# A change to a kernel

A Trainium2 kernel in Tile for eight cores. Each change is traced through the code before it is run; then its result is given, and at the end why.

## The inputs

From the reference program:

~~~python
D_MODEL = 1024
BATCH = 1
SEQ = 2048
DEPTH = 2
GRID_W = 64
CTX_LEN = 256
N_MIXERS = 3
NORM_EPS = 1e-6
A_WIDTH = 2 * D_MODEL
A_CHUNK = 128
A_GROUPS = 8
B_WIDTH = 2 * D_MODEL
B_WINDOWS = (2, 4, 8, 16)
B_GROUP_W = B_WIDTH // len(B_WINDOWS)
C_HEAD_DIM = 64
C_Q_HEADS = D_MODEL // C_HEAD_DIM
C_KV_HEADS = C_Q_HEADS // 4
C_GROUP = C_Q_HEADS // C_KV_HEADS
C_QW = C_Q_HEADS * C_HEAD_DIM
C_KVW = C_KV_HEADS * C_HEAD_DIM
C_WINDOW = 128
C_BLOCK = 128
ROPE_THETA = 10000.0
kernel_name = 'hybrid_gmlp_pool_swa_prefix_dit'
_first_inputs = setup_float32
_narrow_inputs = setup_float32
~~~

The reference program's inputs, by name, type and shape, before any split over the cores:

~~~text
x: bfloat16 [1, 2048, 1024]
c: bfloat16 [1, 1024]
ctx: bfloat16 [1, 256, 1024]
c_ctx: bfloat16 [1024]
ada_w: bfloat16 [2, 1024, 3072]
ada_b: bfloat16 [2, 3072]
norm_g: bfloat16 [2, 1024]
final_g: bfloat16 [1024]
gmlp_w_in: bfloat16 [1, 1024, 6144]
gmlp_vnorm_g: bfloat16 [1, 2048]
gmlp_vnorm_b: bfloat16 [1, 2048]
gmlp_w_s: bfloat16 [1, 8, 128, 128]
gmlp_b_s: bfloat16 [1, 8, 128]
gmlp_w_out: bfloat16 [1, 2048, 1024]
pool_w_in: bfloat16 [1, 1024, 4096]
pool_w_grp: bfloat16 [1, 4, 512, 512]
pool_scale: bfloat16 [1, 2048]
pool_w_out: bfloat16 [1, 2048, 1024]
attn_w_in: bfloat16 [0, 1024, 2560]
attn_sink: bfloat16 [0, 16]
attn_w_out: bfloat16 [0, 1024, 1024]
~~~

## The kernel

This version passes the check below.

~~~python
import ml_dtypes
import numpy as np
import concourse.bass as bass
import concourse.tile as tile
from concourse import mybir
from concourse.libnrt import ArmIdentity
from concourse.kernels.custom_comms.operand import get_peer_info
BF = mybir.dt.bfloat16
F32 = mybir.dt.float32
ACT = mybir.ActivationFunctionType
ALU = mybir.AluOpType
ENG = mybir.EngineType
ALL8 = ("core_a", "core_b", "hbm")
EPS = 1e-6
WINDOWS = (2, 4, 8, 16)
SEQ = 2048
RING = 7
T = 256
D = 1024
W2 = 2048
WARM = 30
def input_shard_spec():
    return {
        "x": (None, ALL8, None),
        "c": (None, ALL8),
        "ada_w": (None, ALL8, None),
    }
def _tables():
    tab = np.zeros((8, 128, 80), np.float32)
    for r in range(8):
        for g, w in enumerate(WINDOWS):
            for e in range(16):
                t = r * T + (e if e < 8 else T - 16 + e)
                cnt = min(t + w // 2, SEQ) - max(t - w // 2, 0)
                tab[r, :, g * 16 + e] = w / cnt
        for e in range(8):
            if r > 0:
                tab[r, (r - 1) * 16 + 8 + e, 64 + e] = 1.0
            if r < 7:
                tab[r, (r + 1) * 16 + e, 72 + e] = 1.0
    eye = np.eye(128, dtype=np.float32)
    s2 = np.array([[float(r % 16 == q) for q in range(16)] for r in range(128)], np.float32)
    return tab, np.concatenate([eye, s2], axis=1).astype(ml_dtypes.bfloat16)
def kernel(tc, ins, outs):
    nc = tc.nc
    out = outs[0]
    groups = [list(range(8))]
    edge_np, const_np = _tables()
    edge_dram = nc.inline_tensor(edge_np, name="edge_table")
    const_dram = nc.inline_tensor(const_np, name="const_table")
    pid = nc.partition_id()
    def after(inst, dep, why):
        tc.add_manual_dep(
            inst.ins, dep.ins.name,
            mybir.DependencyInfo(mybir.DependencyClass.Sync, mybir.DependencyReason.DATA), reason=why,
        )
    with (
        tc.sbuf_pool(name="const", bufs=1) as cp,
        tc.sbuf_pool(name="work", bufs=2) as sp,
        tc.sbuf_pool(name="wts", bufs=RING) as wp,
        tc.sbuf_pool(name="big", bufs=1) as vp,
        tc.psum_pool(name="psum", bufs=6) as pp,
        tc.psum_pool(name="psmall", bufs=2) as ps,
    ):
        c_col = cp.tile([128, 1], BF, name="c_col")
        nc.scalar.dma_start(c_col[:], ins["c"][:, :].rearrange("o p -> p o"), allow_slow_non_contiguous=True)
        ktab = cp.tile([128, 144], BF, name="ktab")
        eye_b = ktab[:, 0:128]
        s16 = ktab[:, 128:144]
        nc.scalar.dma_start(ktab[:], const_dram[:, :])
        ada0 = wp.tile([128, 2048], BF, name="ada0", tag="w")
        for h in range(2):
            nc.sync.dma_start(ada0[:, h * 1024 : (h + 1) * 1024], ins["ada_w"][0, :, h * 1024 : (h + 1) * 1024])
        x_sb = cp.tile([128, 2, D], BF, name="x_sb", tag="XH")
        for c in range(2):
            nc.sync.dma_start(x_sb[:, c, :], ins["x"][0, c * 128 : (c + 1) * 128, :])
        prow = cp.tile([112, 128], BF, name="prow")
        nc.sync.dma_start(prow[48:96, :], ins["ada_b"][:, :].rearrange("l (k p) -> (l k) p", p=128))
        nc.sync.dma_start(prow[0:16, :], ins["norm_g"][:, :].rearrange("l (k p) -> (l k) p", p=128))
        nc.sync.dma_start(prow[16:32, :], ins["gmlp_vnorm_g"][0].rearrange("(k p) -> k p", p=128))
        nc.sync.dma_start(prow[32:48, :], ins["pool_scale"][0].rearrange("(k p) -> k p", p=128))
        nc.sync.dma_start(prow[96:112, :], ins["gmlp_vnorm_b"][0].rearrange("(k p) -> k p", p=128))
        ones_b = cp.tile([128, 128], BF, name="ones_b")
        nc.vector.memset(ones_b[:], 1.0)
        condz = cp.tile([128, 256], BF, name="condz")
        nc.vector.memset(condz[:], 0.0)
        neg_half = cp.tile([128, 8], F32, name="neg_half")
        nc.vector.memset(neg_half[:], -0.5)
        warm = cp.tile([128, 1], F32, name="warm")
        nc.vector.memset(warm[:], 0.0)
        nc.scalar.activation(warm[:], warm[:], ACT.Gelu_apprx_tanh)
        def rsqrt_mean(dst, src, n, scale):
            nc.vector.tensor_scalar(dst, src, scale, EPS, ALU.mult, ALU.add)
            nc.gpsimd.tensor_tensor(dst, dst, neg_half[:, 0:n], ALU.pow)
        def wload(src, n=1):
            t = wp.tile([128, 8, 512], BF, name="wchunk", tag="w")
            s = src.rearrange("(k p) n -> p k n", p=128)
            nc.sync.dma_start(t[:], s)
            return t
        def wload_rows(src, gate):
            t = wp.tile([128, 4, 1024], BF, name="wchunk_r", tag="w")
            after(nc.sync.dma_start(t[:], src.rearrange("(k p) n -> p k n", p=128)), gate, "behind an exchange")
            return t
        w_in = ins["gmlp_w_in"][0]
        wv = vp.tile([128, 4, 8, 512], BF, name="wv", tag="W4")
        gvt = cp.tile([128, 2, W2], BF, name="gvt", tag="YP")
        gv = [gvt[:, c, :] for c in range(2)]
        vst = [sp.tile([128, 4, 6], F32, name=f"vst{c}", tag=f"vst{c}", bufs=1) for c in range(2)]
        def v_out(j, c, pv):
            nc.scalar.activation(gv[c][:, j * 512 : (j + 1) * 512], pv[:], ACT.Gelu_apprx_tanh)
            nc.vector.bn_stats(vst[c][:, j, :], gv[c][:, j * 512 : (j + 1) * 512])
        with tc.manual_schedule(engines={ENG.PE, ENG.Activation, ENG.DVE}):
            pwarm = ps.tile([128, 128], F32, name="pwarm", tag="s")
            def keep_warm(n):
                for i in range(n):
                    nc.tensor.matmul(pwarm[:], ones_b[:], ones_b[:], start=True, stop=True)
            keep_warm(WARM)
            c_th = cp.tile([128, 1], F32, name="c_th")
            nc.scalar.activation(c_th[:], c_col[:], ACT.Tanh, scale=0.5)
            cond = cp.tile([128, 1], F32, name="cond")
            nc.vector.scalar_tensor_tensor(cond[:], c_th[:], 1.0, c_col[:], ALU.add, ALU.mult)
            nc.vector.tensor_scalar(condz[:, 0:256:17], ones_b[:, 0:16], cond[:], 0.5, ALU.mult, ALU.mult)
            all1 = cp.tile([128, 128], BF, name="all1")
            all2 = cp.tile([128, 256], BF, name="all2")
            pa = ps.tile([16, 128], F32, name="pa", tag="s")
            for q in range(16):
                nc.tensor.matmul(pa[:], condz[:, q * 16 : (q + 1) * 16], ada0[:, q * 128 : (q + 1) * 128], start=(q == 0), stop=(q == 15))
            arow = cp.tile([16, 128], BF, name="arow")
            ssq = cp.tile([128, 2, 2], F32, name="ssq")
            rstd0 = cp.tile([128, 2], F32, name="rstd0")
            junks = cp.tile([128, 2, D], BF, name="junks", tag="XA")
            def squares(c):
                nc.scalar.activation(junks[:, c, 0:512], x_sb[:, c, 0:512], ACT.Square, accum_out=ssq[:, c, 0:1])
                nc.vector.scalar_tensor_tensor(
                    junks[:, c, 512:D], x_sb[:, c, 512:D], 1.0, x_sb[:, c, 512:D], ALU.mult, ALU.mult, accum_out=ssq[:, c, 1:2]
                )
            squares(0)
            acopy = nc.scalar.copy(arow[:], pa[:])
            with tc.collective(replica_groups=groups, shared_outs=[all1[:], all2[:]], sems=1) as cc:
                inc = cc.remote_dma_broadcast_einops(all1[:], arow[:], remote_sem=cc.sems[0], repeat="R p f -> S (R p) f")
                cc.wait_inc(cc.sems[0], inc, acquire=[all1[:]])
            def load_v(j, n=1):
                src = w_in[:, 2048 + j * 512 : 2048 + (j + 1) * 512].rearrange("(k p) n -> p k n", p=128)
                st = 8 // n
                for i in range(n):
                    after(
                        nc.sync.dma_start(wv[:, j, i * st : (i + 1) * st, :], src[:, i * st : (i + 1) * st, :]),
                        acopy, "behind an exchange",
                    )
            load_v(0, 4)
            wsr = cp.tile([128, 8, 128], BF, name="wsr")
            after(nc.sync.dma_start(wsr[:], ins["gmlp_w_s"][0].rearrange("g p q -> p g q")), acopy, "behind an exchange")
            load_v(1)
            bs_bc = cp.tile([128, 1024], BF, name="bs_bc")
            after(
                nc.sync.dma_start(bs_bc[:], ins["gmlp_b_s"][0].rearrange("(o g) p -> o (g p)", o=1).broadcast_to([128, 1024])),
                acopy, "behind an exchange",
            )
            for j in range(2, 4):
                load_v(j)
            squares(1)
            nc.vector.tensor_tensor(rstd0[:], ssq[:, :, 0], ssq[:, :, 1], ALU.add)
            rsqrt_mean(rstd0[:], rstd0[:], 2, 1.0 / D)
            xT = cp.tile([128, 8, T], BF, name="xT", tag="XT1")
            h0T = cp.tile([128, 8, T], BF, name="h0T", tag="HS")
            def transposes(right, name):
                tiles = [pp.tile([128, 2, T], F32, name=name, tag="b") for m in range(4)]
                for c in range(2):
                    for n in range(8):
                        nc.tensor.matmul(tiles[n // 2][:, n % 2, c * 128 : (c + 1) * 128], x_sb[:, c, n * 128 : (n + 1) * 128], right(c), start=True, stop=True)
                return tiles
            pcol = ps.tile([128, 112], F32, name="pcol", tag="s")
            pxr = transposes(lambda c: eye_b, "pxr")
            nc.tensor.matmul(pcol[:], prow[:], eye_b[0:112, 0:112], start=True, stop=True)
            for m in (1, 2, 3):
                nc.scalar.copy(xT[:, m * 2 : m * 2 + 2, :], pxr[m][:])
            par = cp.tile([128, 112], F32, name="par")
            nc.vector.tensor_copy(par[:], pcol[:])
            vng = par[:, 16:32]
            psc = par[:, 32:48]
            vnb = par[:, 96:112]
            idd = cp.tile([128, 2, 128], BF, name="idd")
            for c in range(2):
                nc.vector.tensor_scalar(idd[:, c, :], eye_b, rstd0[:, c : c + 1], None, ALU.mult)
            nc.vector.tensor_copy(xT[:, 0:2, :], pxr[0][:])
            pxn = transposes(lambda c: idd[:, c, :], "pxn")
            ada_col = cp.tile([128, 48], F32, name="ada_col")
            gain = cp.tile([128, 2, 8], F32, name="gain")
            pt = ps.tile([128, 16], F32, name="pt", tag="s")
            nc.tensor.matmul(pt[:], all1[:], s16, start=True, stop=True)
            nc.vector.tensor_tensor(ada_col[:, 0:16], pt[:], par[:, 48:64], ALU.add)
            nc.vector.scalar_tensor_tensor(gain[:, 0, :], ada_col[:, 8:16], 1.0, par[:, 0:8], ALU.add, ALU.mult)
            for n in range(8):
                if n // 2 % 2:
                    nc.scalar.activation(h0T[:, n, :], pxn[n // 2][:, n % 2, :], ACT.Identity, scale=gain[:, 0, n : n + 1], bias=ada_col[:, n : n + 1])
                else:
                    nc.vector.tensor_scalar(h0T[:, n, :], pxn[n // 2][:, n % 2, :], gain[:, 0, n : n + 1], ada_col[:, n : n + 1], ALU.mult, ALU.add)
            pv0 = [pp.tile([128, 512], F32, name="pv", tag="b") for c in range(2)]
            for k in (0, 2, 1, 3, 4, 6, 5, 7):
                for c in range(2):
                    nc.tensor.matmul(pv0[c][:], h0T[:, k, c * 128 : (c + 1) * 128], wv[:, 0, k, :], start=(k == 0), stop=(k == 7))
            for c in range(2):
                v_out(0, c, pv0[c])
        wsT = cp.tile([128, 8, 128], BF, name="wsT")
        sbias = cp.tile([128, 16, 128], F32, name="sbias", tag="SB")
        def spatial_weights():
            for h in range(2):
                pw = pp.tile([128, 4, 128], F32, name="pw", tag="b")
                for g in range(4):
                    nc.tensor.matmul(pw[:, g, :], wsr[:, h * 4 + g, :], eye_b, start=True, stop=True)
                nc.scalar.copy(wsT[:, h * 4 : h * 4 + 4, :], pw[:])
        def spatial_bias():
            for h in range(2):
                pr = ps.tile([128, 4, 128], F32, name="pr", tag="s")
                nc.tensor.matmul(pr[:].rearrange("p g q -> p (g q)"), ones_b[:], wsT[:, h * 4 : h * 4 + 4, :].rearrange("p g q -> p (g q)"), start=True, stop=True)
                for i in range(8):
                    ct = h * 8 + i
                    g = ct // 2
                    nc.vector.scalar_tensor_tensor(
                        sbias[:, ct, :], pr[:, g % 4, :], vnb[:, ct : ct + 1], bs_bc[:, g * 128 : (g + 1) * 128], ALU.mult, ALU.add
                    )
        vhat = cp.tile([128, 2, W2], BF, name="vhat", tag="VY")
        spatial_weights()
        for j in range(1, 4):
            for c in range(2):
                pv = pp.tile([128, 512], F32, name="pv", tag="b")
                for k in range(8):
                    nc.tensor.matmul(pv[:], h0T[:, k, c * 128 : (c + 1) * 128], wv[:, j, k, :], start=(k == 0), stop=(k == 7))
                v_out(j, c, pv)
            if j == 1:
                spatial_bias()
        for c in range(2):
            mv = sp.tile([128, 2], F32, name="mv", tag="mv", bufs=2)
            nc.vector.bn_aggr(mv[:], vst[c][:].rearrange("p a b -> p (a b)"))
            rv = sp.tile([128, 1], F32, name="rv", tag="rv", bufs=2)
            rsqrt_mean(rv[:], mv[:, 1:2], 1, 1.0)
            nc.vector.tensor_scalar(vhat[:, c, :], gv[c], mv[:, 0:1], rv[:], ALU.subtract, ALU.mult)
        yT = cp.tile([128, 16, T], BF, name="yT", tag="YP")
        with tc.manual_schedule(engines={ENG.PE}):
            for j in range(4):
                wu = wload(w_in[:, j * 512 : (j + 1) * 512])
                wg = wload(w_in[:, 4096 + j * 512 : 4096 + (j + 1) * 512])
                if j == 3:
                    acol2 = cp.tile([128, 32], BF, name="acol2")
                    nc.vector.tensor_copy(acol2[:], pa2[:])
                    pr2 = ps.tile([16, 256], F32, name="pr2", tag="s")
                    for h in range(2):
                        nc.tensor.matmul(pr2[:, h * 128 : (h + 1) * 128], acol2[:, h * 16 : (h + 1) * 16], eye_b, start=True, stop=True)
                    arow2 = cp.tile([16, 256], BF, name="arow2")
                    nc.vector.tensor_copy(arow2[:], pr2[:])
                    with tc.collective(replica_groups=groups, shared_outs=[all2[:]], sems=1) as cc:
                        inc = cc.remote_dma_broadcast_einops(all2[:], arow2[:], remote_sem=cc.sems[0], repeat="R p f -> S (R p) f")
                        cc.wait_inc(cc.sems[0], inc, acquire=[all2[:]])
                if j == 1:
                    ada1 = wp.tile([128, 4096], BF, name="ada1", tag="w")
                    nc.sync.dma_start(ada1[:, 0:1024], ins["ada_w"][0, :, 2048:3072])
                    nc.sync.dma_start(ada1[:, 1024:4096], ins["ada_w"][1, :, :])
                if j == 2:
                    pa2 = ps.tile([128, 32], F32, name="pa2", tag="s")
                    for t in range(32):
                        nc.tensor.matmul(pa2[:, t : t + 1], ada1[:, t * 128 : (t + 1) * 128], condz[:, 0:1], start=True, stop=True)
                for i in range(2):
                    pu = pp.tile([128, 2, T], F32, name="pu", tag="b")
                    pg = pp.tile([128, 2, T], F32, name="pg", tag="b")
                    for half in range(2):
                        cs = (i * 2 + half) * 128
                        for k in range(8):
                            nc.tensor.matmul(pu[:, half, :], wu[:, k, cs : cs + 128], h0T[:, k, :], start=(k == 0), stop=(k == 7))
                    for half in range(2):
                        cs = (i * 2 + half) * 128
                        for k in range(8):
                            nc.tensor.matmul(pg[:, half, :], wg[:, k, cs : cs + 128], h0T[:, k, :], start=(k == 0), stop=(k == 7))
                    gu = sp.tile([128, 2, T], BF, name="gu", tag="gu", bufs=2)
                    nc.scalar.activation(gu[:], pu[:], ACT.Gelu_apprx_tanh)
                    th = sp.tile([128, 2, T], BF, name="th", tag="th", bufs=3)
                    nc.scalar.activation(th[:], pg[:], ACT.Tanh, scale=0.5)
                    sg = sp.tile([128, 2, T], BF, name="sg", tag="sg", bufs=2)
                    nc.vector.scalar_tensor_tensor(sg[:], th[:], 1.0, pg[:], ALU.add, ALU.mult)
                    ug = sp.tile([128, 2, T], BF, name="ug", tag="ug", bufs=2)
                    nc.vector.tensor_tensor(ug[:], sg[:], gu[:], ALU.mult)
                    pq = pp.tile([128, 2, 2, 128], F32, name="pq", tag="b")
                    tt = sp.tile([128, 2, 2, 128], BF, name="tt", tag="tt", bufs=2)
                    for half in range(2):
                        ct = j * 4 + i * 2 + half
                        for c in range(2):
                            nc.tensor.matmul(pq[:, half, c, :], vhat[:, c, ct * 128 : (ct + 1) * 128], wsT[:, ct // 2, :], start=True, stop=True)
                    for half in range(2):
                        ct = j * 4 + i * 2 + half
                        nc.vector.scalar_tensor_tensor(
                            tt[:, half], pq[:, half], vng[:, ct : ct + 1],
                            sbias[:, ct, :].unsqueeze(1).broadcast_to([128, 2, 128]), ALU.mult, ALU.add,
                        )
                    ct0 = j * 4 + i * 2
                    nc.vector.tensor_tensor(
                        yT[:, ct0 : ct0 + 2, :], tt[:].rearrange("p h c t -> p h (c t)"), ug[:], ALU.mult
                    )
        pt2 = ps.tile([128, 32], F32, name="pt2", tag="s")
        for h in range(2):
            nc.tensor.matmul(pt2[:, h * 16 : (h + 1) * 16], all2[:, h * 128 : (h + 1) * 128], s16, start=True, stop=True)
        nc.vector.tensor_tensor(ada_col[:, 16:48], pt2[:], par[:, 64:96], ALU.add)
        nc.vector.scalar_tensor_tensor(gain[:, 1, :], ada_col[:, 32:40], 1.0, par[:, 8:16], ALU.add, ALU.mult)
        shift1 = ada_col[:, 24:32]
        gate0 = cp.tile([128, 8], F32, name="gate0")
        nc.vector.tensor_scalar(gate0[:], ada_col[:, 16:24], 0.5, None, ALU.mult)
        w_in1 = ins["pool_w_in"][0]
        wo = []
        for j in range(4):
            t = wp.tile([128, 16, 256], BF, name="wo", tag="w")
            nc.sync.dma_start(t[:], ins["gmlp_w_out"][0][:, j * 256 : (j + 1) * 256].rearrange("(k p) n -> p k n", p=128))
            wo.append(t)
        wpr = wp.tile([128, 2, W2], BF, name="wpr", tag="w")
        nc.gpsimd.dma_start(wpr[:, 0, :], ins["pool_w_in"][0, bass.ds(pid * 128, 128), 0:W2])
        weff_mine = wpr[:, 0, :]
        wgrp = []
        for h in range(2):
            t = wp.tile([128, 2, 4, 512], BF, name="wgrp", tag="w")
            nc.sync.dma_start(
                t[:].rearrange("p g k n -> p (g k) n"),
                ins["pool_w_grp"][0, h * 2 : h * 2 + 2].rearrange("g (k p) n -> p (g k) n", p=128),
            )
            wgrp += [t[:, 0], t[:, 1]]
        wg1 = [wload(w_in1[:, 2048 + j * 512 : 2048 + (j + 1) * 512]) for j in range(4)]
        etab = cp.tile([128, 80], F32, name="etab")
        nc.gpsimd.dma_start(etab[:], edge_dram[bass.ds(pid, 1), :, :].rearrange("o p f -> (o p) f"))
        edge = etab[:, 0:64].rearrange("p (a b) -> p a b", a=4)
        sel = cp.tile([128, 16], BF, name="sel")
        nc.vector.tensor_copy(sel[:], etab[:, 64:80])
        fg_bc = cp.tile([128, D], BF, name="fg_bc")
        nc.sync.dma_start(fg_bc[:], ins["final_g"][:].rearrange("(o n) -> o n", o=1).broadcast_to([128, D]))
        x1T = cp.tile([128, 8, T], BF, name="x1T")
        xg = cp.tile([128, 8, T], BF, name="xg", tag="XG")
        sq = cp.tile([128, 8, T], BF, name="sq", tag="HS")
        pss = ps.tile([128, 2, 8], F32, name="pss", tag="s")
        rstd1 = cp.tile([128, 2], F32, name="rstd1")
        dg = cp.tile([128, 2, 128], BF, name="dg")
        rb = cp.tile([128, T], BF, name="rb")
        hx = cp.tile([128, 8, 272], BF, name="hx")
        h1T = cp.tile([128, 8, T], BF, name="h1T", tag="XH")
        hh = cp.tile([128, 8, 16], BF, name="hh")
        hrow = cp.tile([16, D], BF, name="hrow")
        hall = cp.tile([128, D], BF, name="hall")
        hss = cp.tile([128, 1], F32, name="hss")
        gdiag = cp.tile([128, 8, 128], BF, name="gdiag", tag="GD")
        sg1 = cp.tile([128, 16, T], BF, name="sg1", tag="SB")
        weff = vp.tile([128, 8, W2], BF, name="weff", tag="W4")
        x1 = cp.tile([128, 2, D], BF, name="x1", tag="X1")
        y1T = cp.tile([128, 16, T], BF, name="y1T", tag="VY")
        g1bc = cp.tile([128, D], F32, name="g1bc")
        gain1 = gain[:, 1, :]
        def sumsq(n):
            for c in range(2):
                nc.tensor.matmul(pss[:, c, n : n + 1], sq[:, n, c * 128 : (c + 1) * 128], ones_b[:, 0:1], start=True, stop=True)
        def transpose_rows(m):
            pwt = pp.tile([128, 4, 128], F32, name="pwt", tag="b")
            for i in range(4):
                nc.tensor.matmul(pwt[:, i, :], wpr[:, 0, (m * 4 + i) * 128 : (m * 4 + i + 1) * 128], eye_b, start=True, stop=True)
            nc.scalar.copy(wpr[:, 1, m * 512 : (m + 1) * 512], pwt[:].rearrange("p a b -> p (a b)"))
        def weff_mm(g):
            pwe = pp.tile([128, 512], F32, name="pwe", tag="b")
            for k in range(4):
                nc.tensor.matmul(pwe[:], wpr[:, 1, (g * 4 + k) * 128 : (g * 4 + k + 1) * 128], wgrp[g][:, k, :], start=(k == 0), stop=(k == 3))
            return pwe
        def weff_copy(g, pwe, act):
            dst = weff_mine[:, g * 512 : (g + 1) * 512]
            if act:
                return nc.scalar.activation(dst, pwe[:], ACT.Copy, scale=1.0 / WINDOWS[g])
            return nc.vector.tensor_scalar(dst, pwe[:], 1.0 / WINDOWS[g], None, ALU.mult)
        def token_norm(m):
            nc.vector.tensor_tensor(
                hx[:, m * 2 : m * 2 + 2, 8:264], xg[:, m * 2 : m * 2 + 2, :], rb[:].unsqueeze(1).broadcast_to([128, 2, T]), ALU.mult
            )
            for n in (m * 2, m * 2 + 1):
                if n in (1, 3, 5):
                    nc.scalar.activation(h1T[:, n, :], hx[:, n, 8:264], ACT.Identity, bias=shift1[:, n : n + 1])
                else:
                    nc.vector.tensor_scalar(h1T[:, n, :], hx[:, n, 8:264], shift1[:, n : n + 1], None, ALU.add)
        def gate_pair(dt):
            pg = pp.tile([128, 2, T], F32, name="pg1", tag="b")
            for half in range(2):
                d = dt + half
                for k in range(8):
                    nc.tensor.matmul(pg[:, half, :], wg1[d // 4][:, k, (d % 4) * 128 : (d % 4 + 1) * 128], h1T[:, k, :], start=(k == 0), stop=(k == 7))
            th = sp.tile([128, 2, T], BF, name="th1", tag="th", bufs=3)
            nc.scalar.activation(th[:], pg[:], ACT.Tanh, scale=0.5)
            nc.vector.scalar_tensor_tensor(sg1[:, dt : dt + 2, :], th[:], 1.0, pg[:], ALU.add, ALU.mult)
        pyp = cp.tile([128, 2, 8, T], BF, name="pyp", tag="YP")
        pooled = [
            pyp[:, 0], pyp[:, 1],
            cp.tile([128, 8, T], BF, name="pool2", tag="XA"),
            cp.tile([128, 8, T], BF, name="pool3", tag="HS"),
        ]
        sums = [[sp.tile([128, 4, 272], BF, name=f"s{lev}{b}", tag=f"s{lev % 2}{b}", bufs=1) for b in range(2)] for lev in range(4)]
        span = [(1, 272), (2, 271), (4, 269), (8, 265)]
        def window_sum(lev, b):
            lo, hi = span[lev]
            nxt = sums[lev][b]
            if lev == 0:
                cur = hx[:, b * 4 : b * 4 + 4, :]
                nc.vector.tensor_tensor(nxt[:, :, lo:hi], cur[:, :, lo - 1 : hi - 1], cur[:, :, lo:hi], ALU.add)
            else:
                cur, sh = sums[lev - 1][b], 1 << (lev - 1)
                nc.vector.tensor_tensor(nxt[:, :, lo:hi], cur[:, :, lo - sh : hi - sh], cur[:, :, lo + sh : hi + sh], ALU.add)
        def centre(g, b):
            cur = sums[g][b]
            hw = sp.tile([128, 4, T], BF, name="hw", tag="hw", bufs=3)
            nc.scalar.mul(hw[:], hx[:, b * 4 : b * 4 + 4, 8:264], float(WINDOWS[g]))
            dst = pooled[g][:, b * 4 : b * 4 + 4, :]
            nc.vector.tensor_tensor(dst, cur[:, :, 8:264], hw[:], ALU.subtract)
            se = sp.tile([128, 4, 2, 8], BF, name="se", tag="se", bufs=2)
            for e in range(2):
                nc.vector.tensor_tensor(
                    se[:, :, e, :], cur[:, :, 8 + e * 248 : 16 + e * 248],
                    edge[:, g, e * 8 : e * 8 + 8].unsqueeze(1).broadcast_to([128, 4, 8]), ALU.mult,
                )
            for e in range(2):
                nc.vector.tensor_tensor(dst[:, :, e * 248 : e * 248 + 8], se[:, :, e, :], hw[:, :, e * 248 : e * 248 + 8], ALU.subtract)
        def mix_tile(dt):
            pm = pp.tile([128, T], F32, name="pm", tag="b")
            for k in range(8):
                nc.tensor.matmul(pm[:], weff[:, k, dt * 128 : (dt + 1) * 128], pooled[dt // 4][:, k, :], start=(k == 0), stop=(k == 7))
            nc.vector.scalar_tensor_tensor(y1T[:, dt, :], pm[:], psc[:, dt : dt + 1], sg1[:, dt, :], ALU.mult, ALU.mult)
        def x1_rows(h, c):
            px1 = pp.tile([128, 512], F32, name="px1", tag="b")
            for i in range(4):
                nc.tensor.matmul(px1[:, i * 128 : (i + 1) * 128], x1T[:, h * 4 + i, c * 128 : (c + 1) * 128], eye_b, start=True, stop=True)
            return px1
        def x1_copy(h, c, px1):
            nc.scalar.copy(x1[:, c, h * 512 : (h + 1) * 512], px1[:])
        with (
            tc.collective(replica_groups=groups, shared_outs=[hall[:], weff[:]], sems=2) as cc,
            tc.manual_schedule(engines={ENG.PE, ENG.Activation, ENG.DVE}),
        ):
            for n in range(8):
                nc.vector.tensor_scalar(gdiag[:, n, :], eye_b, ada_col[:, 40 + n : 41 + n], 0.5, ALU.mult, ALU.mult)
            for n in range(8):
                po = pp.tile([128, T], F32, name="po", tag="b")
                for k in range(16):
                    nc.tensor.matmul(po[:], wo[n // 2][:, k, (n % 2) * 128 : (n % 2 + 1) * 128], yT[:, k, :], start=(k == 0), stop=(k == 15))
                nc.vector.scalar_tensor_tensor(x1T[:, n, :], po[:], gate0[:, n : n + 1], xT[:, n, :], ALU.mult, ALU.add)
                nc.scalar.activation(sq[:, n, :], x1T[:, n, :], ACT.Square)
                nc.scalar.mul(xg[:, n, :], x1T[:, n, :], gain1[:, n : n + 1])
                if n:
                    sumsq(n - 1)
                if n in (5, 6):
                    for m in range(2):
                        transpose_rows((n - 5) * 2 + m)
            for e in range(2):
                nc.vector.tensor_copy(hh[:, :, e * 8 : e * 8 + 8], x1T[:, :, e * 248 : e * 248 + 8])
            pwe0 = weff_mm(0)
            for h in range(2):
                ph = pp.tile([16, 512], F32, name="ph", tag="b")
                for i in range(4):
                    nc.tensor.matmul(ph[:, i * 128 : (i + 1) * 128], hh[:, h * 4 + i, :], eye_b, start=True, stop=True)
                nc.scalar.copy(hrow[:, h * 512 : (h + 1) * 512], ph[:])
            inc = cc.remote_dma_broadcast_einops(hall[:], hrow[:], remote_sem=cc.sems[0], repeat="R p f -> S (R p) f")
            cc.wait_inc(cc.sems[0], inc, acquire=[hall[:]])
            sumsq(7)
            nc.vector.tensor_reduce(rstd1[:], pss[:], mybir.AxisListType.X, ALU.add)
            rsqrt_mean(rstd1[:], rstd1[:], 2, 1.0 / D)
            weff_copy(0, pwe0, True)
            pwe1 = weff_mm(1)
            weff_copy(1, pwe1, True)
            px00 = x1_rows(0, 0)
            px01 = x1_rows(0, 1)
            for c in range(2):
                nc.vector.tensor_scalar(dg[:, c, :], eye_b, rstd1[:, c : c + 1], None, ALU.mult)
            prb = ps.tile([128, T], F32, name="prb", tag="s")
            for c in range(2):
                nc.tensor.matmul(prb[:, c * 128 : (c + 1) * 128], ones_b[:], dg[:, c, :], start=True, stop=True)
            nc.scalar.copy(rb[:], prb[:])
            x1_copy(0, 0, px00)
            pwe2 = weff_mm(2)
            pwe3 = weff_mm(3)
            token_norm(0)
            x1_copy(0, 1, px01)
            token_norm(1)
            weff_copy(2, pwe2, True)
            token_norm(2)
            token_norm(3)
            wlast = weff_copy(3, pwe3, False)
            inc = cc.remote_dma_broadcast_einops(weff[:], weff_mine, remote_sem=cc.sems[1], repeat="R p f -> S p R f")
            cc.wait_inc(cc.sems[1], inc, acquire=[weff[:]])
            for c in range(2):
                x1_copy(1, c, x1_rows(1, c))
            for h in range(2):
                pgb = pp.tile([128, 512], F32, name="pgb", tag="b")
                nc.tensor.matmul(pgb[:], ones_b[:], gdiag[:, h * 4 : h * 4 + 4, :].rearrange("p a b -> p (a b)"), start=True, stop=True)
                nc.scalar.copy(g1bc[:, h * 512 : (h + 1) * 512], pgb[:])
            gate_pair(0)
            nc.scalar.activation(pyp[:, 1, 0:4, :].rearrange("p a b -> p (a b)"), hall[:], ACT.Square, accum_out=hss[:])
            rsqrt_mean(hss[:], hss[:], 1, 1.0 / D)
            nc.vector.tensor_scalar(hall[:], hall[:], hss[:], None, ALU.mult)
            gate_pair(2)
            gate_pair(4)
            phx = ps.tile([128, 8, 16], F32, name="phx", tag="s")
            for n in range(8):
                nc.tensor.matmul(phx[:, n, :], hall[:, n * 128 : (n + 1) * 128], sel[:], start=True, stop=True)
            for e in range(2):
                nc.vector.tensor_tensor(
                    hx[:, :, e * 264 : e * 264 + 8], phx[:, :, e * 8 : e * 8 + 8],
                    gain1.unsqueeze(2).broadcast_to([128, 8, 8]), ALU.mult,
                )
            window_sum(0, 0)
            window_sum(0, 1)
            gate_pair(6)
            centre(0, 0)
            gate_pair(8)
            centre(0, 1)
            gate_pair(10)
            window_sum(1, 0)
            window_sum(1, 1)
            gate_pair(12)
            centre(1, 0)
            gate_pair(14)
            centre(1, 1)
            for g in range(4):
                nxt = g + 2
                for i in range(4):
                    if nxt < 4:
                        if i < 2:
                            window_sum(nxt, i)
                        else:
                            centre(nxt, i - 2)
                    mix_tile(g * 4 + i)
        wo1 = [wload_rows(ins["pool_w_out"][0][g * 512 : (g + 1) * 512, :], wlast) for g in range(4)]
        node = [ArmIdentity(k, n=128) for k in range(128)]
        by_logical = {a.logical: a for a in node}
        gall = vp.tile([128, 2, 2, 4, D], BF, name="gall", tag="W4")
        gaths = [[gall[:, c, h] for h in range(2)] for c in range(2)]
        junk = cp.tile([128, D], BF, name="junk", tag="XH")
        with tc.collective(replica_groups=groups, shared_outs=[gall[:]], sems=14) as cc:
            for c in range(2):
                gath = gaths[c]
                osb = cp.tile([128, D], BF, name=f"osb{c}")
                x2 = sp.tile([128, D], BF, name="x2", tag="x2", bufs=1)
                xf = sp.tile([128, D], BF, name="xf", tag="xf", bufs=1)
                ss = sp.tile([128, 4], F32, name="ss", tag="ss", bufs=2)
                sst = sp.tile([128, 4], F32, name="sst", tag="sst", bufs=2)
                blocks = ((0, 512), (512, 512)) if c == 0 else ((0, 512), (512, 256), (768, 128), (896, 128))
                for h, (h0, hn) in enumerate(blocks):
                    hs = slice(h0, h0 + hn)
                    pf = pp.tile([128, hn], F32, name=f"pf{h}", tag="b")
                    for a in range(4):
                        for k in range(4):
                            nc.tensor.matmul(
                                pf[:], y1T[:, a * 4 + k, c * 128 : (c + 1) * 128], wo1[a][:, k, hs],
                                start=(a == 0 and k == 0), stop=(a == 3 and k == 3),
                            )
                    t1 = sp.tile([128, hn], BF, name="t1", tag="t1", bufs=2)
                    nc.vector.tensor_tensor(t1[:], pf[:], g1bc[:, hs], ALU.mult)
                    nc.vector.tensor_tensor(x2[:, hs], t1[:], x1[:, c, hs], ALU.add)
                    nc.scalar.activation(junk[:, hs], x2[:, hs], ACT.Square, scale=1.0 / 32, accum_out=ss[:, h : h + 1])
                    if h < len(blocks) - 1:
                        prev = EPS if h == 0 else sst[:, h - 1 : h]
                        nc.vector.tensor_scalar(sst[:, h : h + 1], ss[:, h : h + 1], prev, None, ALU.add)
                    nc.vector.tensor_tensor(xf[:, hs], x2[:, hs], fg_bc[:, hs], ALU.mult)
                h = len(blocks) - 1
                rs = sst[:, h : h + 1]
                nc.vector.tensor_tensor(rs, ss[:, h : h + 1], sst[:, h - 1 : h], ALU.add)
                nc.gpsimd.tensor_tensor(rs, rs, neg_half[:, 0:1], ALU.pow)
                nc.vector.tensor_scalar(osb[:], xf[:], rs, None, ALU.mult)
                for arm in tc.SwitchCoreId([ENG.Pool, ENG.SP, ENG.Activation], n=128):
                    rank = arm.logical % 8
                    if rank:
                        to = get_peer_info(arm.pa, by_logical[arm.logical - rank].pa)
                        cc.remote_dma(
                            gath[rank // 4][:, rank % 4, :], osb[:], remote_sem=cc.sems[c * 7 + rank - 1],
                            pid=to.peer_pid, routing_id=to.peer_routing_id, dma_engine_mask=to.peer_dma_mask,
                        )
                    else:
                        if c == 0:
                            cc.wait_entry_barrier(synchronizes=[])
                        nc.sync.dma_start(out[0, c * 128 : (c + 1) * 128, :], osb[:])
                        for r in range(1, 8):
                            n_inc = get_peer_info(by_logical[arm.logical + r].pa, arm.pa).peer_dma_mask.bit_count()
                            cc.wait_inc(cc.sems[c * 7 + r - 1], n_inc, acquire=[gath[r // 4][:, r % 4, :]])
                            row = r * T + c * 128
                            (nc.scalar if c and r % 2 == 0 else nc.sync).dma_start(out[0, row : row + 128, :], gath[r // 4][:, r % 4, :])
~~~

## The check

Each version is built for the chip and then run in the instruction-level simulator with its race detector on. The run must end, and the outputs must be finite and agree with the reference within bounds. A version can fail by a data race, a semaphore race, a deadlock, NaN or inf, wrong values, a read of memory that it has not written, or a refusal by the build. The simulator fills memory that was never written with NaN and refuses most reads of bytes that still belong to an earlier tile. Tile gives a tile its slot at its first write; tiles of one tag take their slots in the order in which the code first writes them, while other ready work may be reordered; a deadlock over slots is found when the kernel is built.

## Change 1, to the kernel above

~~~diff
--- before.py
+++ after.py
@@ -69,14 +69,20 @@
         s16 = ktab[:, 128:144]
         nc.scalar.dma_start(ktab[:], const_dram[:, :])
         ada0 = wp.tile([128, 2048], BF, name="ada0", tag="w")
-        for h in range(2):
-            nc.sync.dma_start(ada0[:, h * 1024 : (h + 1) * 1024], ins["ada_w"][0, :, h * 1024 : (h + 1) * 1024])
         x_sb = cp.tile([128, 2, D], BF, name="x_sb", tag="XH")
         for c in range(2):
             nc.sync.dma_start(x_sb[:, c, :], ins["x"][0, c * 128 : (c + 1) * 128, :])
+            nc.sync.dma_start(ada0[:, c * 1024 : (c + 1) * 1024], ins["ada_w"][0, :, c * 1024 : (c + 1) * 1024])
+        wv = vp.tile([128, 4, 8, 512], BF, name="wv", tag="W4")
+        def load_v(j, k0, kn, gate=None):
+            src = ins["gmlp_w_in"][0][:, 2048 + j * 512 : 2048 + (j + 1) * 512].rearrange("(k p) n -> p k n", p=128)
+            d = nc.sync.dma_start(wv[:, j, k0 : k0 + kn, :], src[:, k0 : k0 + kn, :])
+            if gate is not None:
+                after(d, gate, "behind an exchange")
         prow = cp.tile([112, 128], BF, name="prow")
         nc.sync.dma_start(prow[48:96, :], ins["ada_b"][:, :].rearrange("l (k p) -> (l k) p", p=128))
         nc.sync.dma_start(prow[0:16, :], ins["norm_g"][:, :].rearrange("l (k p) -> (l k) p", p=128))
+        load_v(0, 0, 2)
         nc.sync.dma_start(prow[16:32, :], ins["gmlp_vnorm_g"][0].rearrange("(k p) -> k p", p=128))
         nc.sync.dma_start(prow[32:48, :], ins["pool_scale"][0].rearrange("(k p) -> k p", p=128))
         nc.sync.dma_start(prow[96:112, :], ins["gmlp_vnorm_b"][0].rearrange("(k p) -> k p", p=128))
@@ -102,7 +108,6 @@
             after(nc.sync.dma_start(t[:], src.rearrange("(k p) n -> p k n", p=128)), gate, "behind an exchange")
             return t
         w_in = ins["gmlp_w_in"][0]
-        wv = vp.tile([128, 4, 8, 512], BF, name="wv", tag="W4")
         gvt = cp.tile([128, 2, W2], BF, name="gvt", tag="YP")
         gv = [gvt[:, c, :] for c in range(2)]
         vst = [sp.tile([128, 4, 6], F32, name=f"vst{c}", tag=f"vst{c}", bufs=1) for c in range(2)]
@@ -122,68 +127,67 @@
             nc.vector.tensor_scalar(condz[:, 0:256:17], ones_b[:, 0:16], cond[:], 0.5, ALU.mult, ALU.mult)
             all1 = cp.tile([128, 128], BF, name="all1")
             all2 = cp.tile([128, 256], BF, name="all2")
-            pa = ps.tile([16, 128], F32, name="pa", tag="s")
-            for q in range(16):
-                nc.tensor.matmul(pa[:], condz[:, q * 16 : (q + 1) * 16], ada0[:, q * 128 : (q + 1) * 128], start=(q == 0), stop=(q == 15))
-            arow = cp.tile([16, 128], BF, name="arow")
             ssq = cp.tile([128, 2, 2], F32, name="ssq")
             rstd0 = cp.tile([128, 2], F32, name="rstd0")
             junks = cp.tile([128, 2, D], BF, name="junks", tag="XA")
+            idd = cp.tile([128, 2, 128], BF, name="idd")
+            xT = cp.tile([128, 8, T], BF, name="xT", tag="XT1")
+            h0T = cp.tile([128, 8, T], BF, name="h0T", tag="HS")
             def squares(c):
                 nc.scalar.activation(junks[:, c, 0:512], x_sb[:, c, 0:512], ACT.Square, accum_out=ssq[:, c, 0:1])
                 nc.vector.scalar_tensor_tensor(
                     junks[:, c, 512:D], x_sb[:, c, 512:D], 1.0, x_sb[:, c, 512:D], ALU.mult, ALU.mult, accum_out=ssq[:, c, 1:2]
                 )
+                nc.vector.tensor_tensor(rstd0[:, c : c + 1], ssq[:, c, 0:1], ssq[:, c, 1:2], ALU.add)
+                rsqrt_mean(rstd0[:, c : c + 1], rstd0[:, c : c + 1], 1, 1.0 / D)
+            def transposes(tiles, c, right):
+                for n in range(8):
+                    nc.tensor.matmul(tiles[n // 2][:, n % 2, c * 128 : (c + 1) * 128], x_sb[:, c, n * 128 : (n + 1) * 128], right, start=True, stop=True)
+            pxr = [pp.tile([128, 2, T], F32, name="pxr", tag="b") for m in range(4)]
+            pa = ps.tile([16, 128], F32, name="pa", tag="s")
+            def ada_mm(q0):
+                for q in range(q0, q0 + 8):
+                    nc.tensor.matmul(pa[:], condz[:, q * 16 : (q + 1) * 16], ada0[:, q * 128 : (q + 1) * 128], start=(q == 0), stop=(q == 15))
+            transposes(pxr, 0, eye_b)
+            ada_mm(0)
+            transposes(pxr, 1, eye_b)
+            ada_mm(8)
+            arow = cp.tile([16, 128], BF, name="arow")
             squares(0)
+            squares(1)
+            for m in (0, 1):
+                nc.scalar.copy(xT[:, m * 2 : m * 2 + 2, :], pxr[m][:])
             acopy = nc.scalar.copy(arow[:], pa[:])
             with tc.collective(replica_groups=groups, shared_outs=[all1[:], all2[:]], sems=1) as cc:
                 inc = cc.remote_dma_broadcast_einops(all1[:], arow[:], remote_sem=cc.sems[0], repeat="R p f -> S (R p) f")
                 cc.wait_inc(cc.sems[0], inc, acquire=[all1[:]])
-            def load_v(j, n=1):
-                src = w_in[:, 2048 + j * 512 : 2048 + (j + 1) * 512].rearrange("(k p) n -> p k n", p=128)
-                st = 8 // n
-                for i in range(n):
-                    after(
-                        nc.sync.dma_start(wv[:, j, i * st : (i + 1) * st, :], src[:, i * st : (i + 1) * st, :]),
-                        acopy, "behind an exchange",
-                    )
-            load_v(0, 4)
+            for k0 in (2, 4, 6):
+                load_v(0, k0, 2, acopy)
+            for k0 in (0, 4):
+                load_v(1, k0, 4, acopy)
             wsr = cp.tile([128, 8, 128], BF, name="wsr")
             after(nc.sync.dma_start(wsr[:], ins["gmlp_w_s"][0].rearrange("g p q -> p g q")), acopy, "behind an exchange")
-            load_v(1)
+            load_v(2, 0, 8, acopy)
             bs_bc = cp.tile([128, 1024], BF, name="bs_bc")
             after(
                 nc.sync.dma_start(bs_bc[:], ins["gmlp_b_s"][0].rearrange("(o g) p -> o (g p)", o=1).broadcast_to([128, 1024])),
                 acopy, "behind an exchange",
             )
-            for j in range(2, 4):
-                load_v(j)
-            squares(1)
-            nc.vector.tensor_tensor(rstd0[:], ssq[:, :, 0], ssq[:, :, 1], ALU.add)
-            rsqrt_mean(rstd0[:], rstd0[:], 2, 1.0 / D)
-            xT = cp.tile([128, 8, T], BF, name="xT", tag="XT1")
-            h0T = cp.tile([128, 8, T], BF, name="h0T", tag="HS")
-            def transposes(right, name):
-                tiles = [pp.tile([128, 2, T], F32, name=name, tag="b") for m in range(4)]
-                for c in range(2):
-                    for n in range(8):
-                        nc.tensor.matmul(tiles[n // 2][:, n % 2, c * 128 : (c + 1) * 128], x_sb[:, c, n * 128 : (n + 1) * 128], right(c), start=True, stop=True)
-                return tiles
+            load_v(3, 0, 8, acopy)
+            for c in range(2):
+                nc.vector.tensor_scalar(idd[:, c, :], eye_b, rstd0[:, c : c + 1], None, ALU.mult)
             pcol = ps.tile([128, 112], F32, name="pcol", tag="s")
-            pxr = transposes(lambda c: eye_b, "pxr")
             nc.tensor.matmul(pcol[:], prow[:], eye_b[0:112, 0:112], start=True, stop=True)
-            for m in (1, 2, 3):
-                nc.scalar.copy(xT[:, m * 2 : m * 2 + 2, :], pxr[m][:])
             par = cp.tile([128, 112], F32, name="par")
             nc.vector.tensor_copy(par[:], pcol[:])
             vng = par[:, 16:32]
             psc = par[:, 32:48]
             vnb = par[:, 96:112]
-            idd = cp.tile([128, 2, 128], BF, name="idd")
-            for c in range(2):
-                nc.vector.tensor_scalar(idd[:, c, :], eye_b, rstd0[:, c : c + 1], None, ALU.mult)
-            nc.vector.tensor_copy(xT[:, 0:2, :], pxr[0][:])
-            pxn = transposes(lambda c: idd[:, c, :], "pxn")
+            nc.scalar.copy(xT[:, 4:6, :], pxr[2][:])
+            nc.vector.tensor_copy(xT[:, 6:8, :], pxr[3][:])
+            pxn = [pp.tile([128, 2, T], F32, name="pxn", tag="b") for m in range(4)]
+            for c in range(2):
+                transposes(pxn, c, idd[:, c, :])
             ada_col = cp.tile([128, 48], F32, name="ada_col")
             gain = cp.tile([128, 2, 8], F32, name="gain")
             pt = ps.tile([128, 16], F32, name="pt", tag="s")
@@ -220,7 +224,6 @@
                         sbias[:, ct, :], pr[:, g % 4, :], vnb[:, ct : ct + 1], bs_bc[:, g * 128 : (g + 1) * 128], ALU.mult, ALU.add
                     )
         vhat = cp.tile([128, 2, W2], BF, name="vhat", tag="VY")
-        spatial_weights()
         for j in range(1, 4):
             for c in range(2):
                 pv = pp.tile([128, 512], F32, name="pv", tag="b")
@@ -228,6 +231,8 @@
                     nc.tensor.matmul(pv[:], h0T[:, k, c * 128 : (c + 1) * 128], wv[:, j, k, :], start=(k == 0), stop=(k == 7))
                 v_out(j, c, pv)
             if j == 1:
+                spatial_weights()
+            if j == 2:
                 spatial_bias()
         for c in range(2):
             mv = sp.tile([128, 2], F32, name="mv", tag="mv", bufs=2)
@@ -238,8 +243,8 @@
         yT = cp.tile([128, 16, T], BF, name="yT", tag="YP")
         with tc.manual_schedule(engines={ENG.PE}):
             for j in range(4):
+                wg = wload(w_in[:, 4096 + j * 512 : 4096 + (j + 1) * 512])
                 wu = wload(w_in[:, j * 512 : (j + 1) * 512])
-                wg = wload(w_in[:, 4096 + j * 512 : 4096 + (j + 1) * 512])
                 if j == 3:
                     acol2 = cp.tile([128, 32], BF, name="acol2")
                     nc.vector.tensor_copy(acol2[:], pa2[:])
@@ -252,6 +257,8 @@
                         inc = cc.remote_dma_broadcast_einops(all2[:], arow2[:], remote_sem=cc.sems[0], repeat="R p f -> S (R p) f")
                         cc.wait_inc(cc.sems[0], inc, acquire=[all2[:]])
                 if j == 1:
+                    etab = cp.tile([128, 80], F32, name="etab")
+                    nc.gpsimd.dma_start(etab[:], edge_dram[bass.ds(pid, 1), :, :].rearrange("o p f -> (o p) f"))
                     ada1 = wp.tile([128, 4096], BF, name="ada1", tag="w")
                     nc.sync.dma_start(ada1[:, 0:1024], ins["ada_w"][0, :, 2048:3072])
                     nc.sync.dma_start(ada1[:, 1024:4096], ins["ada_w"][1, :, :])
@@ -260,24 +267,15 @@
                     for t in range(32):
                         nc.tensor.matmul(pa2[:, t : t + 1], ada1[:, t * 128 : (t + 1) * 128], condz[:, 0:1], start=True, stop=True)
                 for i in range(2):
-                    pu = pp.tile([128, 2, T], F32, name="pu", tag="b")
                     pg = pp.tile([128, 2, T], F32, name="pg", tag="b")
                     for half in range(2):
                         cs = (i * 2 + half) * 128
                         for k in range(8):
-                            nc.tensor.matmul(pu[:, half, :], wu[:, k, cs : cs + 128], h0T[:, k, :], start=(k == 0), stop=(k == 7))
-                    for half in range(2):
-                        cs = (i * 2 + half) * 128
-                        for k in range(8):
                             nc.tensor.matmul(pg[:, half, :], wg[:, k, cs : cs + 128], h0T[:, k, :], start=(k == 0), stop=(k == 7))
-                    gu = sp.tile([128, 2, T], BF, name="gu", tag="gu", bufs=2)
-                    nc.scalar.activation(gu[:], pu[:], ACT.Gelu_apprx_tanh)
                     th = sp.tile([128, 2, T], BF, name="th", tag="th", bufs=3)
                     nc.scalar.activation(th[:], pg[:], ACT.Tanh, scale=0.5)
                     sg = sp.tile([128, 2, T], BF, name="sg", tag="sg", bufs=2)
                     nc.vector.scalar_tensor_tensor(sg[:], th[:], 1.0, pg[:], ALU.add, ALU.mult)
-                    ug = sp.tile([128, 2, T], BF, name="ug", tag="ug", bufs=2)
-                    nc.vector.tensor_tensor(ug[:], sg[:], gu[:], ALU.mult)
                     pq = pp.tile([128, 2, 2, 128], F32, name="pq", tag="b")
                     tt = sp.tile([128, 2, 2, 128], BF, name="tt", tag="tt", bufs=2)
                     for half in range(2):
@@ -290,10 +288,17 @@
                             tt[:, half], pq[:, half], vng[:, ct : ct + 1],
                             sbias[:, ct, :].unsqueeze(1).broadcast_to([128, 2, 128]), ALU.mult, ALU.add,
                         )
+                    ug = sp.tile([128, 2, T], BF, name="ug", tag="ug", bufs=2)
+                    nc.vector.tensor_tensor(ug[:], tt[:].rearrange("p h c t -> p h (c t)"), sg[:], ALU.mult)
+                    pu = pp.tile([128, 2, T], F32, name="pu", tag="b")
+                    for half in range(2):
+                        cs = (i * 2 + half) * 128
+                        for k in range(8):
+                            nc.tensor.matmul(pu[:, half, :], wu[:, k, cs : cs + 128], h0T[:, k, :], start=(k == 0), stop=(k == 7))
+                    gu = sp.tile([128, 2, T], BF, name="gu", tag="gu", bufs=2)
+                    nc.scalar.activation(gu[:], pu[:], ACT.Gelu_apprx_tanh)
                     ct0 = j * 4 + i * 2
-                    nc.vector.tensor_tensor(
-                        yT[:, ct0 : ct0 + 2, :], tt[:].rearrange("p h c t -> p h (c t)"), ug[:], ALU.mult
-                    )
+                    nc.vector.tensor_tensor(yT[:, ct0 : ct0 + 2, :], ug[:], gu[:], ALU.mult)
         pt2 = ps.tile([128, 32], F32, name="pt2", tag="s")
         for h in range(2):
             nc.tensor.matmul(pt2[:, h * 16 : (h + 1) * 16], all2[:, h * 128 : (h + 1) * 128], s16, start=True, stop=True)
@@ -320,11 +325,8 @@
             )
             wgrp += [t[:, 0], t[:, 1]]
         wg1 = [wload(w_in1[:, 2048 + j * 512 : 2048 + (j + 1) * 512]) for j in range(4)]
-        etab = cp.tile([128, 80], F32, name="etab")
-        nc.gpsimd.dma_start(etab[:], edge_dram[bass.ds(pid, 1), :, :].rearrange("o p f -> (o p) f"))
         edge = etab[:, 0:64].rearrange("p (a b) -> p a b", a=4)
         sel = cp.tile([128, 16], BF, name="sel")
-        nc.vector.tensor_copy(sel[:], etab[:, 64:80])
         fg_bc = cp.tile([128, D], BF, name="fg_bc")
         nc.sync.dma_start(fg_bc[:], ins["final_g"][:].rearrange("(o n) -> o n", o=1).broadcast_to([128, D]))
         x1T = cp.tile([128, 8, T], BF, name="x1T")
@@ -431,8 +433,6 @@
             tc.manual_schedule(engines={ENG.PE, ENG.Activation, ENG.DVE}),
         ):
             for n in range(8):
-                nc.vector.tensor_scalar(gdiag[:, n, :], eye_b, ada_col[:, 40 + n : 41 + n], 0.5, ALU.mult, ALU.mult)
-            for n in range(8):
                 po = pp.tile([128, T], F32, name="po", tag="b")
                 for k in range(16):
                     nc.tensor.matmul(po[:], wo[n // 2][:, k, (n % 2) * 128 : (n % 2 + 1) * 128], yT[:, k, :], start=(k == 0), stop=(k == 15))
@@ -441,6 +441,10 @@
                 nc.scalar.mul(xg[:, n, :], x1T[:, n, :], gain1[:, n : n + 1])
                 if n:
                     sumsq(n - 1)
+                if n == 2:
+                    nc.vector.tensor_copy(sel[:], etab[:, 64:80])
+                    for m in range(8):
+                        nc.vector.tensor_scalar(gdiag[:, m, :], eye_b, ada_col[:, 40 + m : 41 + m], 0.5, ALU.mult, ALU.mult)
                 if n in (5, 6):
                     for m in range(2):
                         transpose_rows((n - 5) * 2 + m)
@@ -549,15 +553,18 @@
                     t1 = sp.tile([128, hn], BF, name="t1", tag="t1", bufs=2)
                     nc.vector.tensor_tensor(t1[:], pf[:], g1bc[:, hs], ALU.mult)
                     nc.vector.tensor_tensor(x2[:, hs], t1[:], x1[:, c, hs], ALU.add)
-                    nc.scalar.activation(junk[:, hs], x2[:, hs], ACT.Square, scale=1.0 / 32, accum_out=ss[:, h : h + 1])
+                    if h < len(blocks) - 1:
+                        nc.scalar.activation(junk[:, hs], x2[:, hs], ACT.Square, scale=1.0 / 32, accum_out=ss[:, h : h + 1])
+                    else:
+                        nc.vector.scalar_tensor_tensor(
+                            junk[:, hs], x2[:, hs], 1.0 / D, x2[:, hs], ALU.mult, ALU.mult, accum_out=ss[:, h : h + 1]
+                        )
+                        rs = sst[:, h : h + 1]
+                        nc.gpsimd.tensor_scalar(rs, ss[:, h : h + 1], sst[:, h - 1 : h], -0.5, ALU.add, ALU.pow)
                     if h < len(blocks) - 1:
                         prev = EPS if h == 0 else sst[:, h - 1 : h]
                         nc.vector.tensor_scalar(sst[:, h : h + 1], ss[:, h : h + 1], prev, None, ALU.add)
                     nc.vector.tensor_tensor(xf[:, hs], x2[:, hs], fg_bc[:, hs], ALU.mult)
-                h = len(blocks) - 1
-                rs = sst[:, h : h + 1]
-                nc.vector.tensor_tensor(rs, ss[:, h : h + 1], sst[:, h - 1 : h], ALU.add)
-                nc.gpsimd.tensor_tensor(rs, rs, neg_half[:, 0:1], ALU.pow)
                 nc.vector.tensor_scalar(osb[:], xf[:], rs, None, ALU.mult)
                 for arm in tc.SwitchCoreId([ENG.Pool, ENG.SP, ENG.Activation], n=128):
                     rank = arm.logical % 8
~~~

### Trace

1. Hunks in order.
 - Prologue loads: `ada0` halves interleave with `x_sb` halves. `wv` (tag W4) and `load_v(j, k0, kn, gate)` move up, and `load_v(0, 0, 2)` loses its gate.
 - First manual block: `pxr`, `pa`, `ada_mm`, `squares`, `idd`, `xT` copies and `pxn` are reordered; `rstd0` is computed per column.
 - `spatial_weights` moves after j=1, `spatial_bias` after j=2.
 - GMLP loop: `wg` is loaded before `wu`; order pg, pq, pu; product regrouped. `etab` DMA moves to j=1.
 - Pool block: `sel` and `gdiag` move to n=2.
 - Tail: last block's squares go to VectorE, and a GpSimd `tensor_scalar` does add and pow.

2. Names and bytes of the early loads. `after` is defined at the top of `kernel`, and `load_v` uses `ins["gmlp_w_in"][0]` directly, so `w_in` being bound later is harmless. Coverage of `wv`: j=0 gets k 0:2, then 2:4, 4:6, 6:8; j=1 gets 0:4 and 4:8; j=2 and j=3 get 0:8. All 32 slices are written before the `pv` matmuls. First writers of W4 stay `wv`, `weff`, `gall`. `ada0` columns 0:1024 and 1024:2048 are both loaded, as are both `x_sb` halves.

3. Could a gated DMA on the SP queue block something that `acopy` needs? `acopy` reads `pa`, which needs `condz`, `ada0` and, through PE order, `x_sb` and `ktab`. The SP loads among these are written before the first gated `load_v(0, 2, 2, acopy)`, and `ktab` and `c_col` ride the ACT queue ahead of the activations. `prow` is also loaded before the gated ones. No cycle.

4. PSUM tag "b", six slots. `pxr` 0..3 take slots 0..3. `transposes(pxn, c, ...)` writes tile n // 2: `pxn[0]` and `pxn[1]` take slots 4 and 5, `pxn[2]` needs a release. Who gives it? `for m in (0, 1): nc.scalar.copy(xT..., pxr[m][:])`, which ACT runs before `acopy`. `pxn[3]` takes the other. The copies need only the `pxr` matmuls, earlier on PE. `pxr[2]` is read by ACT into xT 4:6 and `pxr[3]` by VectorE into 6:8, so all eight `xT` planes exist. No circle.

5. PSUM tag "s", two slots: `pwarm`, `pa`, `pcol`, `pt`. `pcol` takes the slot of `pwarm`, last touched by the warm matmuls; `pt` takes that of `pa` after `acopy`, or of `pcol` after the `par` copy. Both readers stand before `pt` in code.

6. Does interleaving damage the `pa` sum? `ada_mm(0)` does q=0..7 with start only at q=0; then sixteen-column-block transposes of half 1 run with start=True; `ada_mm(8)` does q=8..15, stop at 15. The Trainium skill's PSUM page states that a starting matmul clears the written bits of its own 2 KiB bank only. `pa` lies in its own bank, since PSUM tiles are padded to one bank, so the bits survive and q=8 accumulates. Within a `pxr` bank each region is a single start/stop matmul, and cleared bits do not change data.

7. `rstd0`: for c=0, ACT writes ssq[:,0,0], VectorE writes ssq[:,0,1], VectorE adds to rstd0[:,0:1], scales, and GpSimd raises to -0.5 with `neg_half[:, 0:1]`. c=1 does the same on its column. `idd[:, c, :]` reads the column afterwards; the tile dependency covers GpSimd to VectorE. The previous version added both columns at once with equal arithmetic. VectorE waiting on GpSimd does not hold anything GpSimd needs.

8. `spatial_weights` after j=1 writes both halves of `wsT`; `spatial_bias` after j=2 reads them, then `pq` reads `wsT` and `tt` reads `sbias` in the later loop. `pw` falls between `pv` tiles in tag "b", all drained by ACT.

9. Ring "w", seven slots: ada0 s0, wg0 s1, wu0 s2, wg1 s3, wu1 s4, ada1 s5, wg2 s6. wu2 reuses s0, free after `ada_mm(8)`. wg3 reuses s1 after the j=0 `pg` matmuls, wu3 s2 after the j=0 `pu`. Those precede j=2 on PE. Then `wo[0]` takes wg1's slot, and so on; every release is earlier on PE.

10. Loop trip j=0, i=0: pg, then th, sg; pq, then tt; ug = tt·sg with both [128, 2, 256] after rearrange; pu, gu; yT[:, 0:2] = ug·gu. The middle trip j=1, i=1 gives ct0=6, the last j=3, i=1 gives 14:16. Three "b" banks per trip leave two trips in six slots. The product has the same three factors; only bf16 rounding moves. The 0.5 for tanh-sigmoid still sits in `gate0`.

11. `etab`: one gpsimd DMA at j=1 writes all 80 columns; `edge` and the `sel` copy at n=2 read it later. Its source `pid` is set at the top. `sel` is written at n=2 and read by `phx` far later. `gdiag` columns read `ada_col[:, 40 + m]`, m=0..7, written from `pt2` before the block; `pgb` reads them after. The inner `m` loops do not disturb `n`.

12. Tail values: ACT uses (x/32)², VectorE uses x·x/1024, the same scale. For c=0, h=0: sst0 = ss0 + EPS; h=1: rs = (ss1 + sst0)^-0.5 in sst1. For c=1, h=0..2 chain into sst2; h=3: (ss3 + sst2)^-0.5. EPS enters once. The guard `if h < len(blocks) - 1` keeps the running sum off the last column, so `rs` is not overwritten. `rs` is bound on the last trip and read by `osb`.

13. Is `nc.gpsimd.tensor_scalar(rs, ss..., sst..., -0.5, ALU.add, ALU.pow)` legal? All operands are [128, 1] F32 in SBUF, and no PSUM is touched. GpSimd already runs `ALU.pow` in `rsqrt_mean`, and a pointer scalar with an immediate is already passed in the `condz` line, on VectorE. The Trainium skill does not say whether GpSimd takes that pair with pow; nothing printed forbids it. The accumulator output `ss` is F32, as in `squares`, so no low-precision sum. `x2` and `junk` are SBUF tiles starting at partition 0.

14. Weighing: no lost writer, slot cycle, open bank or unordered pair was found, and no tile grows. The riskiest new access is the GpSimd pow on `ss` and `sst`, ordered by tile dependencies from the VectorE writes; the residual risk is an operand refusal by the build. The forecast is a pass.

Verdict before the run: it passes the check (chance of passing: 85 in 100).

### Result

The version was refused by the build.

~~~text
AssertionError: tensor_scalar on nc.gpsimd: op0=add and op1=pow must each be one of bypass, add, subtract, mult, max, min, is_equal, is_gt, is_ge, is_le, is_lt, the Pool engine's TENSOR_SCALAR op set (neuron-cc: NCC_IXCG966 "Instruction engine check failed (Pool)"; a bit-vector op pair is a Vector-engine-only form there, NCC_IBIR766). not_equal and the bit-vector ops run on nc.vector.tensor_scalar; divide, pow, mod and abs_max on neither engine's tensor_scalar
~~~

## Trying a fix

The message names one call form: tensor_scalar on nc.gpsimd with op0=add and op1=pow. The only such call is the tail line nc.gpsimd.tensor_scalar(rs, ss[:, h : h + 1], sst[:, h - 1 : h], -0.5, ALU.add, ALU.pow), which change 1 put in place of a VectorE add and a GpSimd tensor_tensor with pow. The message's list for the Pool engine admits add but not pow, and it says that pow runs on neither engine's tensor_scalar, so moving the call to nc.vector does not help. Step 13 took pow in rsqrt_mean as support, but that call is tensor_tensor. A repair must form (ss + sst)^-0.5 without tensor_scalar pow. The two former instructions do so with neg_half. They can stand in the last-block branch, which keeps the VectorE squares and the earlier position. No other printed tensor_scalar uses pow.

~~~diff
--- before.py
+++ after.py
@@ -561,5 +561,6 @@
                         )
                         rs = sst[:, h : h + 1]
-                        nc.gpsimd.tensor_scalar(rs, ss[:, h : h + 1], sst[:, h - 1 : h], -0.5, ALU.add, ALU.pow)
+                        nc.vector.tensor_tensor(rs, ss[:, h : h + 1], sst[:, h - 1 : h], ALU.add)
+                        nc.gpsimd.tensor_tensor(rs, rs, neg_half[:, 0:1], ALU.pow)
                     if h < len(blocks) - 1:
                         prev = EPS if h == 0 else sst[:, h - 1 : h]
~~~

Both replacement forms stand in the passing kernel with the same [128, 1] F32 operands, so the refused pair is gone. The sum for c=0 goes to column 1 and for c=1 to column 3, and EPS still enters once. Tile orders the add, the pow and the osb read. No tile is added. The remaining risk is a fault elsewhere in the large reordering that the build refusal hid; the slot and bank counts show none. Chance of passing: 88 in 100.

The patched version passed the check.

The run confirms that the restored pair is accepted and that the rest of change 1, squares on VectorE included, passes with it; the patched version was not run on a chip. The patch cures the fault. It gives up the fused GpSimd add and pow: the add is a VectorE instruction again. The reordered hunks passed together, and no run tested one of them alone.

## Why change 1 failed

The deciding rule comes from the message: each engine's `tensor_scalar` has its own set of ops, and the build tests `op0` and `op1` of a call against it. Before the change the tail kept to it, because a VectorE `tensor_tensor` made the sum and `ALU.pow` ran as a GpSimd `tensor_tensor` against `neg_half[:, 0:1]`.

On a chip. The build refuses this version, so no program exists and nothing reaches a chip.

The trace in hindsight. Step 13 picked the right line and asked the right question, then closed it wrongly. The `condz` line that it cited for the pointer-plus-immediate pair is on VectorE and uses `ALU.mult` twice, so it says nothing of `pow`, and "nothing printed forbids it" closed the step on the absence of a rule.

The printed code held a hint. `rsqrt_mean` does mult and add in `nc.vector.tensor_scalar`, then leaves that form for `nc.gpsimd.tensor_tensor(dst, dst, neg_half[:, 0:n], ALU.pow)`, keeping a whole tile of -0.5 for an exponent that an immediate would otherwise give. No printed line of the kernel before the change gives `pow` to a `tensor_scalar`.

Step 6 speaks of "sixteen-column-block transposes"; `transposes` issues eight matmuls per half, each with 128 output columns. Its conclusion about `pa` stands. Step 9 says that "every release is earlier on PE"; that is not so for `wpr`, whose `weff_mine` is last read by the broadcast into `weff`, so that send releases its slot. That send needs nothing from `wo1`, so no circle follows, and the patched version built.

To carry over. When a change adds a `tensor_scalar`, alters its ops or moves it to another engine, as this one did by fusing two instructions, check each op against what that engine's `tensor_scalar` accepts; `pow` working in a GpSimd `tensor_tensor` does not carry over.
